# A change to a kernel

A Trainium2 kernel in raw Bass. Each change is traced through the code before it is run; then its result is given, and at the end why.

## The inputs

From the reference program:

~~~python
D_MODEL = 1024
BATCH = 1
SEQ = 256
DEPTH = 1
RET_WIDTH = D_MODEL
RET_HEADS = 8
RET_HEAD_DIM = RET_WIDTH // RET_HEADS
RET_CHUNK = 128
ROPE_BASE = 10000.0
LRU_WIDTH = D_MODEL
LRU_BLOCKS = 8
LRU_BLOCK_DIM = LRU_WIDTH // LRU_BLOCKS
LRU_C = 8.0
CONV_WIDTH = 4
MIX_WIDTH = RET_WIDTH + LRU_WIDTH
IN_SPLITS = (RET_WIDTH, 2 * RET_WIDTH, 3 * RET_WIDTH, 4 * RET_WIDTH, 4 * RET_WIDTH + LRU_WIDTH)
IN_WIDTH = 4 * RET_WIDTH + 2 * LRU_WIDTH
NORM_EPS = 1e-6
D_MIX = D_MODEL
HEAD_DIM = 64
ATTN_WIDTH = D_MIX // 2
CONV_WIDTH_2 = D_MIX // 4
POOL_WIDTH = D_MIX - ATTN_WIDTH - CONV_WIDTH_2
N_ATTN_HEADS = ATTN_WIDTH // HEAD_DIM
POOL_WINDOWS = (2, 4, 8, 16)
N_POOL_GROUPS = len(POOL_WINDOWS)
POOL_GROUP = POOL_WIDTH // N_POOL_GROUPS
CONV_K = 3
MOBA_BLOCK = 256
MOBA_TOP_K = 3
NUM_BUCKETS = 32
MAX_DISTANCE = 1024
D_FF = ((8 * D_MODEL // 3 + 255) // 256) * 256
IN_COLS = 3 * ATTN_WIDTH + 3 * CONV_WIDTH_2 + POOL_WIDTH
DEEPNORM_ALPHA = (2.0 * DEPTH) ** 0.25
def setup_inputs(seed=0):
    out = dict(first_inputs(seed))
    for name, value in second_inputs(seed + 1).items():
        if name != "x":
            out[name + "_2"] = value
    for name, value in third_inputs(seed + 2).items():
        if name != "x":
            out[name + "_3"] = value
    return out
def setup_inputs(seed=0):
    import zlib
    import numpy as np
    out = dict(_drawn_inputs(seed))
    spreads = {}
    factors = {'conv_b': 3.721,
     'gate_a_b': 8.0,
     'gate_x_b': 8.0,
     'mem_norm_3': 8.0,
     'ffn1_norm_3': 5.315,
     'xattn_norm_3': 8.0,
     'ffn2_norm_3': 5.523,
     'rwkv_w1_3': 8.0,
     'rwkv_w2_3': 8.0,
     'rwkv_a0_3': 6.872,
     'rwkv_k_k_3': 8.0,
     'rwkv_k_a_3': 5.341,
     'rwkv_ln_w_3': 6.423,
     'rwkv_ln_b_3': 8.0,
     'gmlp_v_norm_3': 33.467,
     'gmlp_b_s_3': 5.336}
    for name, (base, spread) in spreads.items():
        noise = np.random.default_rng([zlib.crc32(name.encode()), seed]).standard_normal(out[name].shape)
        drawn = base * np.exp(spread * noise) if base else spread * noise
        out[name] = __import__('jax').numpy.asarray(drawn.astype(out[name].dtype))
    for name, factor in factors.items():
        out[name] = (out[name] * factor).astype(out[name].dtype)
    return out
~~~

## The kernel

This version passes the check below. Parts that the changes do not touch are left out, as marked.

~~~python
import math
from contextlib import ExitStack
import numpy as np
import concourse.bass as bass
from concourse import mybir
F32 = mybir.dt.float32
ALU = mybir.AluOpType
ACT = mybir.ActivationFunctionType
AX = mybir.AxisListType
P = 128
T = 256
C = 1024
KB = C // P
UNITS = 6
UNIT = 2048
BANKS = 4
FF = 2816
FFI = FF // 256
# ... lines 19 to 33 stand in the diff
        unit, bank = unit + np_ + nd, bank + np_
    out["end"] = (unit, bank)
    return out
PLAN = plan()
# ... lines 38 to 126 left out
    def step(self, ins):
        self.n += 1
        ins.then_inc(self.sem, 1)
        self.eng.wait_ge(self.sem, self.n)
# ... lines 131 to 133 left out
        self.S = Sems(nc, ctx)
        def sb(name, shape):
            return ctx.enter_context(nc.sbuf_tensor("sb_" + name, shape, F32))
        self.ring = sb("ring", [P, UNITS, UNIT])
# ... lines 138 to 140 left out
        self.xn = sb("xn", [P, KB, T])
        self.sq = sb("sq", [P, KB, T])
        self.rstd = sb("rstd", [P, 512])
        self.std = sb("std", [P, 512])
        self.eps = sb("eps", [P, 4])
        self.th = sb("th", [P, 2, 512])
        self.t1 = sb("t1", [P, 2, 512])
        self.hid = sb("hid", [P, 2, 512])
        self.work = [sb(f"work{i}", [P, KB, T]) for i in range(NWORK)]
        self.small = sb("small", [P, 256])
        self.xg = self.work[6]
        self.gates = self.work[9][:, :, :].rearrange("p a b -> p (a b)")\
            .rearrange("p (g n o) -> p g n o", g=2, n=8)
        self.pad = sb("pad", [P, KB, T + 4])
        self.relb = sb("relb", [P, 8])
        self.relg = sb("relg", [8, 384])
        self.table = sb("table", [P, 8, 384])
        self.wpool = sb("wpool", [P, 2, P])
        self.ps = ctx.enter_context(nc.psum_tensor("ps", [P, 8, 512], F32))
# ... lines 160 to 164 left out
    def wait_loaded(self, eng, n, j=None):
        v = 16 * (n // UNITS + 1)
        eng.wait_ge(self.S[f"unit_loaded{n % UNITS}"], v if j is None else j * 16 + v)
    def wait_done(self, eng, n, j=None):
        v = n // UNITS + 1
        eng.wait_ge(self.S[f"unit_done{n % UNITS}"], v if j is None else j + v)
    def wait_read(self, eng, q, j=None):
        v = q // BANKS + 1
        eng.wait_ge(self.S[f"bank_read{q % BANKS}"], v if j is None else j + v)
    def bank(self, q):
        return self.ps[:, q % BANKS, :]
    def read(self, ins, q):
        ins.then_inc(self.S[f"bank_read{q % BANKS}"], 1)
# ... lines 178 to 204 left out
def norm_units(c, pe, name, k):
    n0, q0 = PLAN[name]
    first_unit(c, pe, n0, q0, c.xg, c.S["xg_ready"], 8 * GAINED.index(k))
    rms_tensor(c, pe, NK[k])
    p_unit(c, pe, n0 + 1, q0 + 1, c.xg)
    pe.wait_ge(c.S["xn_ready"], 8 * NK[k] + 8)
def d_unit(c, pe, n, x2, first, last, j=None):
    c.wait_loaded(pe, n, j)
    w = c.ring[:, n % UNITS, :].rearrange("p (k n) -> p k n", k=2)
    for m in range(KB):
        for k in range(2):
            mm = c.nc.tensor.matmul(c.ps[:, 4 + m // 2, (m % 2) * T:(m % 2) * T + T],
                                    w[:, k, m * P:m * P + P], x2(k),
                                    start=first and k == 0 and m % 2 == 0, stop=last and k == 1,
                                    skip_group_check=True)
        if last and m in (1, 3, 5):
            mm.then_inc(c.S["bank_complete"], 1)
    mm.then_inc(c.S[f"unit_done{n % UNITS}"], 1)
def rms_scalar(c, act, k, r):
    for b in range(4):
        act.wait_ge(c.S["h_ready"], 4 * r + b + 1)
        squares(c, k, b, c.h)
    rms_root(c, act, k)
# ... lines 228 to 238 left out
        mm = c.nc.tensor.matmul(c.ps[:, 4, 0:T], c.c("mean_c"), c.sq[:, b, :], start=b == 0, stop=b == KB - 1)
    mm.then_inc(c.S["mean_sq_ready"], 1)
def gain_blocks(c, b, gain, src):
    for m in (2 * b, 2 * b + 1):
        c.nc.vector.tensor_scalar(c.xg[:, m, :], src[:, m, :], c.p(*gain(m)), None, ALU.mult)\
            .then_inc(c.S["xg_ready"], 1)
# ... lines 245 to 254 left out
def rms_vector_gain(c, dve, k, gain, out, src):
    rms_recip(c, dve, k)
    for b in range(KB):
        c.nc.vector.scalar_tensor_tensor(out=out[:, b, :], in0=src[:, b, :], scalar=c.p(*gain(b)),
                                         in1=c.rstd[:, 0:T], op0=ALU.mult, op1=ALU.mult)\
            .then_inc(c.S["xn_ready"], 1)
def rescaled(c, dve, name, u, out):
    n0, q0 = PLAN[name]
    c.wait_done(dve, n0 + u)
    rstd = c.rstd[:, 0:T].rearrange("p (a t) -> p a t", a=1).to_broadcast([P, 2, T])
    c.read(c.nc.vector.tensor_tensor(out, c.bank(q0 + u).rearrange("p (m t) -> p m t", m=2), rstd, ALU.mult),
           q0 + u)
def wait_bank(c, dve, name, n, b):
    if b < 3:
        dve.wait_ge(c.S["bank_complete"], 3 * DPROJ.index(name) + b + 1)
    else:
        c.wait_done(dve, n)
def add_residual(c, dve, name, n, scale, gain=None):
    r = RESID.index(name)
    for b in range(4):
        wait_bank(c, dve, name, n, b)
        c.nc.vector.scalar_tensor_tensor(
            out=c.h[:, 2 * b:2 * b + 2, :], in0=c.ps[:, 4 + b, :].rearrange("p (m t) -> p m t", m=2),
            scalar=scale, in1=c.h[:, 2 * b:2 * b + 2, :], op0=ALU.mult, op1=ALU.add)\
            .then_inc(c.S["h_ready"], 1)
        dve.wait_ge(c.S["h_ready"], 4 * r + b + 1)
        if gain:
            gain_blocks(c, b, gain, c.h)
def gu_unit(n0, i):
    if i < 2:
        return n0 + 2 * i
    return n0 + 5 + 6 * ((i - 2) // 2) + 3 * (i % 2)
def d_unit_of(n0, i):
    if i == 0:
        return n0 + 4
# ... lines 290 to 296 stand in the diff
        p_unit(c, pe, n, q0 + 2 * i, x, j)
        p_unit(c, pe, n + 1, q0 + 2 * i + 1, x, j)
    def d(i, j=None):
# ... lines 300 to 309 stand in the diff
        gu(2, j)
        d(1, j)
        gu(3, j)
        d(2, j)
    gu(FFI - 1)
    d(FFI - 2)
    d(FFI - 1)
def ffn_loop(eng, body):
    body(0, None)
    body(1, None)
    with eng.Fori(0, (FFI - 3) // 2) as j:
# ... lines 321 to 372 stand in the diff
GAINED = [n for n in NORMS if n not in ("mem", "final")]
RESID = ["b1_out", "l0_ffn1", "rw_out", "l0_xo", "l0_ffn2",
         "l1_ffn1", "gm_out", "l1_xo", "l1_ffn2"]
HR = {name: 4 * i + 4 for i, name in enumerate(RESID)}
DPROJ = ["b1_out", "b2_out", "b2_ffn"] + RESID[1:]
def b1_scalar(c, act):
    S, nc, W = c.S, c.nc, c.work
# ... lines 380 to 383 left out
    n0, q0 = PLAN["b1_xlru"]
# ... lines 385 to 390 left out
    nc.scalar.activation(c.small[:, 8:16], c.small[:, 0:8], ACT.Exp, scale=-1.0).then_inc(S["b1_exp"], 1)
# ... lines 392 to 396 left out
        bank = c.ps[:, 6 + n % 2, :]
# ... lines 398 to 405 left out
    n0, q0 = PLAN["b1_q"]
# ... lines 407 to 413 left out
    n0, q0 = PLAN["b1_v"]
# ... lines 415 to 422 left out
    def gate(u):
# ... lines 424 to 430 left out
    for p in range(5):
# ... lines 432 to 439 left out
        if p < 4:
            act.wait_ge(S["b1_o"], p + 1)
            nc.scalar.activation(c.t1[:, 0, :], c.ps[:, 6, :], ACT.Copy).then_inc(S["b1_o_read"], 1)
# ... lines 443 to 446 left out
def b1_tensor(c, pe):
    S, nc, W = c.S, c.nc, c.work
# ... lines 449 to 451 left out
        n0, q0 = PLAN["b1_xlru"]
        p_unit(c, pe, n0 + u, q0 + u, c.xn)
    n0, q0 = PLAN["b1_q"]
    pe.wait_ge(S["con_loaded"], 16)
    def rotate(u):
# ... lines 457 to 459 left out
        nc.tensor.matmul(c.ps[:, 4 + u % 2, :], c.c("rot"), c.hid[:, u % 2, :], start=True, stop=True)\
# ... lines 461 to 467 stand in the diff
        for g in range(2):
            mm = nc.tensor.matmul(c.ps[:, 6 + n % 2, g * T:g * T + T], c.gates[:, g, n, :], W[5][:, n, :],
# ... lines 470 to 477 left out
    n0, q1 = PLAN["b1_v"]
# ... lines 479 to 525 left out
    n0, _ = PLAN["b1_out"]
    pe.wait_ge(S["b1_cen"], 4)
    pe.wait_ge(S["b1_var_read"], 4)
    for u in range(8):
        pe.wait_ge(S["b1_y"] if u < 4 else S["b1_y_lru"], u % 4 + 1)
        src = W[0] if u < 4 else W[7]
        d_unit(c, pe, n0 + u, lambda k: src[:, 2 * (u % 4) + k, :], u == 0, u == 7)
def b1_vector(c, dve, ch):
    S, nc, W = c.S, c.nc, c.work
# ... lines 535 to 560 left out
    ch.step(v.scalar_tensor_tensor(out=s[:, 40:48], in0=s[:, 40:48], scalar=2.0, in1=s[:, 16:24],
                                   op0=ALU.mult, op1=ALU.add))
# ... lines 563 to 568 left out
    def conv(b):
        _, q0 = PLAN["b1_xlru"]
# ... lines 571 to 580 left out
    def rotate(u):
        _, q0 = PLAN["b1_q"]
# ... lines 583 to 589 left out
        v.tensor_tensor(dst, dst, c.t1[:, u % 2, :], ALU.add).then_inc(S["b1_rotated"], 1)
    def decay(n):
        tmp = c.sq if n % 2 == 0 else W[8]
        e1, th, tf, e2 = (tmp[:, 2 + k, :] for k in range(4))
        dve.wait_ge(S["b1_gate_i"], n + 1)
        v.scalar_tensor_tensor(out=W[5][:, n, :], in0=tmp[:, 1, :], scalar=1.0, in1=W[5][:, n, :],
                               op0=ALU.add, op1=ALU.mult).then_inc(S["b1_ix"], 1)
        dve.wait_ge(S["b1_gate_ready"], 4 * n + 4)
        ch.step(v.scalar_tensor_tensor(out=W[6][:, n, :], in0=e1, scalar=1.0, in1=th,
                                       op0=ALU.add, op1=ALU.mult))
        ch.step(v.tensor_scalar(W[6][:, n, :], W[6][:, n, :], 1.0, None, ALU.add))
        v.scalar_tensor_tensor(out=W[7][:, n, :], in0=e2, scalar=1.0, in1=tf,
                               op0=ALU.add, op1=ALU.mult).then_inc(S["b1_gate_used"], 1)
# ... lines 603 to 610 left out
            decay(u - 5)
    for n in range(3, 8):
# ... lines 613 to 619 stand in the diff
        dve.wait_ge(S["b1_gate_tanh"], u + 1)
        c.read(v.scalar_tensor_tensor(out=dst, in0=c.th[:, u % 2, :], scalar=1.0, in1=c.bank(qg + u),
                                      op0=ALU.add, op1=ALU.mult), qg + u)
# ... lines 623 to 628 left out
        ch.step(v.scalar_tensor_tensor(out=W[0][sl], in0=W[0][sl], scalar=0.5, in1=W[9][sl],
                                       op0=ALU.mult, op1=ALU.mult))
# ... lines 631 to 672 left out
def at(v, step, j):
    return v if j is None else j * step + v
def ln_tensor(c, pe, k):
    S, mm = c.S, c.nc.tensor.matmul
# ... lines 677 to 679 left out
        ins = mm(c.ps[:, 4, 0:T], c.c("mean_c"), c.h[:, b, :], start=b == 0, stop=b == KB - 1)
# ... lines 681 to 684 left out
        ins = mm(c.ps[:, 5, 0:T], c.c("mean_c"), c.sq[:, b, :], start=b == 0, stop=b == KB - 1)
# ... lines 686 to 689 left out
    S = c.S
# ... lines 691 to 695 left out
    n0, q0 = PLAN[("mem_k", "mem_v")[k]]
# ... lines 697 to 701 left out
def ln_vector(c, dve, k, n, gain, bias, ch):
    S, v = c.S, c.nc.vector
# ... lines 704 to 716 left out
    for b in range(KB):
        dve.wait_ge(S["ln_sq"], k + 1)
        ch.step(v.scalar_tensor_tensor(out=c.h[:, b, :], in0=c.h[:, b, :], scalar=c.p(gain, b),
                                       in1=c.rstd[:, 0:T], op0=ALU.mult, op1=ALU.mult))
        v.tensor_scalar(c.h[:, b, :], c.h[:, b, :], c.p(bias, b), None, ALU.add).then_inc(S["ln_out"], 1)
# ... lines 722 to 736 left out
B2_UNITS = {1: "b2_pin", 2: "b2_cc", 4: "b2_cx", 6: "b2_cb"}
# ... lines 738 to 744 stand in the diff
    for name in ("b2_k", "b2_v"):
        n0, q0 = PLAN[name]
# ... lines 747 to 749 left out
            rms_tensor(c, pe, NK["mem"])
    pe.wait_ge(S["std_ready"], NK["mem"] + 1)
    _, qq = PLAN["b2_q"]
    pe.wait_ge(S["b2_bias_read"], 1)
    for s in range(11):
# ... lines 755 to 776 left out
        if s >= 3:
# ... lines 778 to 787 left out
            mm(c.ps[e:e + 64, 7, col:col + T], V.v[:, 0, 64 * hd:64 * hd + 64], pt[:, 0:T],
# ... lines 789 to 795 stand in the diff
    ins.then_inc(S["b2_pool_mm"], 1)
    n0, _ = PLAN["b2_out"]
# ... lines 798 to 803 left out
    pe.wait_ge(S["ln_out"], 8)
    ffn_tensor(c, pe, "b2_ffn", c.h)
    ln_tensor(c, pe, 1)
def mem_unit(c, pe, u):
    n0, q0 = PLAN["mem_k" if u < 4 else "mem_v"]
    if u == 0:
        pe.wait_ge(c.S["xn_ready"], 8 * NK["mem"] + 8)
# ... lines 811 to 817 stand in the diff
    for u in range(2, 6):
        if u == 4:
            rms_root(c, act, NK["mem"])
        c.wait_done(act, n0 + u)
        if u < 4:
            dst = (V.q if u < 2 else V.k)[:, 2 * (u % 2):2 * (u % 2) + 2, :]
            src = c.bank(q0 + u).rearrange("p (m t) -> p m t", m=2)
        else:
            dst = V.v[:, :, (u - 4) * 256:(u - 4) * 256 + 256]
            src = c.bank(q0 + u).rearrange("p (m n) -> p m n", m=2)
# ... lines 828 to 853 left out
    n0, q0 = PLAN["b2_ffn"]
    def body(i, j):
        for g in range(2):
            q = q0 + 2 * i + g
            c.wait_done(act, gu_unit(n0, i) + g, j)
            if i >= 2 and g == 0:
                c.wait_read(act, q0 + 2 * (i - 2) + 1, j)
            for m in range(2):
                blk = 2 * i + m + (22 if g == 0 else 0)
                col = lambda name, k: c.par[:, at(PCOL[name] + k, 4, j):at(PCOL[name] + k, 4, j) + 1] \
                    if j is None else c.par[:, bass.ds(at(PCOL[name] + k, 4, j), 1)]
                nc.scalar.activation(V.cv[2 * g + i % 2][:, m, :],
                                     c.bank(q)[:, m * T:m * T + T], ACT.Identity,
                                     scale=col("ffn_conv_w_2", 88 + blk), bias=col("ffn_conv_b_2", blk))\
                    .then_inc(S["b2_tap0"], 1)
        c.wait_read(act, q0 + 2 * i, j)
        nc.scalar.activation(c.th[:, i % 2, :], V.cv[i % 2].rearrange("p m t -> p (m t)"),
                             ACT.Tanh, scale=0.5).then_inc(S["b2_tanh"], 1)
    ffn_loop(act, body)
    ln_scalar(c, act, 1)
def b2_vector(c, dve, ch):
    S, nc, V = c.S, c.nc, b2_views(c)
# ... lines 876 to 879 left out
    v.tensor_tensor(c.relg[0:8, :], c.ps[0:8, 5, 0:384], c.c("future")[0:8, :], ALU.add)\
        .then_inc(S["b2_bias_read"], 1)
# ... lines 882 to 888 stand in the diff
        if i == 0:
            c.wait_read(dve, PLAN["b2_pin"][1])
        ch.step(v.tensor_copy(V.sums[i][:, :, 0:sh], src[:, :, 0:sh]))
        ch.step(v.tensor_tensor(V.sums[i][:, :, sh:T], src[:, :, sh:T], src[:, :, 0:T - sh], ALU.add))
    def pool_mixer():
# ... lines 894 to 898 left out
        v.tensor_tensor(V.pooled, V.pooled, V.pin, ALU.subtract).then_inc(S["b2_pooled"], 1)
# ... lines 900 to 951 left out
        ins = v.tensor_scalar(V.mix[:, 6 + b, :], c.ps[:, 5, b * T:b * T + T], c.p("pool_scale_2", b), None,
                              ALU.mult)
        ch.step(ins) if b == 0 else ins.then_inc(S["b2_pool"], 1)
    ln_vector(c, dve, 0, PLAN["b2_out"][0] + 3, "ln1_g_2", "ln1_b_2", ch)
    n0, q0 = PLAN["b2_ffn"]
    def body(i, j):
        for g in range(2):
            q = q0 + 2 * i + g
            for tap in (1, 2):
                for m in range(2):
                    blk = 2 * i + m + (22 if g == 0 else 0)
                    k = PCOL["ffn_conv_w_2"] + 44 * (2 - tap) + blk
                    w = c.par[:, k:k + 1] if j is None else c.par[:, bass.ds(at(k, 4, j), 1)]
                    cv = V.cv[2 * g + i % 2][:, m, tap:T]
                    if tap == 1:
                        dve.wait_ge(S["b2_tap0"], at(4 * i + 2 * g + 2, 8, j))
                    else:
                        dve.wait_ge(S["b2_tap"], at(7 * i + (4 if g else 0) + m + 1, 14, j))
                    ins = v.scalar_tensor_tensor(out=cv, in0=c.bank(q)[:, m * T:m * T + T - tap], scalar=w,
                                                 in1=cv, op0=ALU.mult, op1=ALU.add)
                    if g == 0 and tap == 2 and m == 1:
                        c.read(ins, q)
                    else:
                        ins.then_inc(S["b2_tap"], 1)
        dve.wait_ge(S["b2_tanh"], at(i + 1, 2, j))
        c.wait_read(dve, q0 + 2 * i, j)
        v.scalar_tensor_tensor(out=c.t1[:, i % 2, :], in0=c.th[:, i % 2, :], scalar=1.0,
                               in1=V.cv[i % 2].rearrange("p m t -> p (m t)"), op0=ALU.add, op1=ALU.mult)\
            .then_inc(S["b2_half"], 1)
        if i >= 2:
            c.wait_done(dve, d_unit_of(n0, i - 2), j)
        dve.wait_ge(S["b2_tap"], at(7 * i + 7, 14, j))
        dve.wait_ge(S["b2_half"], at(i + 1, 2, j))
        c.read(v.scalar_tensor_tensor(out=c.hid[:, i % 2, :], in0=c.t1[:, i % 2, :], scalar=0.5,
                                      in1=V.cv[2 + i % 2].rearrange("p m t -> p (m t)"),
                                      op0=ALU.mult, op1=ALU.mult), q0 + 2 * i + 1)
    dve.wait_ge(S["b2_o_read"], 4)
    ffn_loop(dve, body)
    ln_vector(c, dve, 1, PLAN["b2_ffn"][0] + 3 * FFI - 1, "ln2_g_2", "ln2_b_2", ch)
# ... lines 991 to 1007 stand in the diff
    norm_units(c, pe, f"l{i}_xq", f"l{i}_x")
    n0, q0 = PLAN[f"l{i}_xq"]
    for u in range(2, 4):
        p_unit(c, pe, n0 + u, q0 + u, c.xn)
    if i == 0:
        for u in range(4):
            c.wait_read(pe, PLAN["mem_k"][1] + u)
            c.wait_read(pe, PLAN["mem_v"][1] + u)
# ... lines 1016 to 1046 left out
    n0, _ = PLAN[f"l{i}_xo"]
# ... lines 1048 to 1050 left out
def xattn_scalar(c, act, i, r):
    S, nc, W = c.S, c.nc, c.work
    rms_scalar(c, act, NK[f"l{i}_x"], r)
    n0, q0 = PLAN[f"l{i}_xq"]
# ... lines 1055 to 1058 left out
    for s in range(7):
        if s < 4:
            act.wait_ge(S["x_max"], 4 * i + s + 1)
            for n in range(2):
                nc.scalar.activation(W[2][:, 2 * s + n, :], c.bank(q0 + s)[:, n * T:n * T + T], ACT.Exp,
                                     scale=1.0 / 16, bias=c.small[:, 4 * s + n:4 * s + n + 1],
# ... lines 1065 to 1081 left out
    S, W, v, m = c.S, c.work, c.nc.vector, c.small
# ... lines 1083 to 1085 left out
    _, q0 = PLAN[f"l{i}_xq"]
# ... lines 1087 to 1104 left out
    S, W, mm = c.S, c.work, c.nc.tensor.matmul
    norm_units(c, pe, "gm_u", "l1_mix")
    n1, _ = PLAN["gm_u"]
    for u in range(2, 8):
        p_unit(c, pe, n1 + u, PLAN["gm_u"][1] + u, c.xn)
    n0, q1 = PLAN["gm_v"]
# ... lines 1111 to 1124 left out
    n0, _ = PLAN["gm_out"]
# ... lines 1126 to 1130 left out
    S, nc, W = c.S, c.nc, c.work
# ... lines 1132 to 1142 left out
    n0, q0 = PLAN["gm_v"]
    for u in range(8):
        c.wait_done(act, n0 + u)
        bank = c.bank(q0 + u).rearrange("p (m n) -> p m n", m=2)
# ... lines 1147 to 1157 left out
    S, W, v, m = c.S, c.work, c.nc.vector, c.small
# ... lines 1159 to 1241 left out
        k = 12 + 12 * 4 + {"z": g, "q": 4 + g}[kind]
    return RW_VEC * n + k + 1
def rw_tensor(c, pe):
    S, nc, W, V, mm = c.S, c.nc, c.work, rw_views(c), c.nc.tensor.matmul
    tr = nc.tensor.transpose
    rms_tensor(c, pe, NK["l0_mix"])
    for i, name in enumerate(("rw_r", "rw_k", "rw_v")):
        n0, q0 = PLAN[name]
        for u in range(4):
            if u == 0:
# ... lines 1252 to 1282 left out
    _, qv = PLAN["rw_v"]
# ... lines 1284 to 1286 left out
    for src, ready in ((W[2], ("rw_z_read", 24)), (W[4], ("rw_tilde", 2)), (W[1], ("rw_pool", 1))):
# ... lines 1288 to 1304 left out
    for n in range(2):
# ... lines 1306 to 1312 left out
        for g in range(4):
            for r in range(4):
                _, e, b = rw_head(4 * g + r)
# ... lines 1316 to 1442 left out
        ins = mm(c.ps[:, b // 2, (b % 2) * T:(b % 2) * T + T], c.c("mean_h"), W[7][:, b, :],
                 start=True, stop=True)
# ... lines 1445 to 1449 left out
        ins = mm(c.ps[:, 4 + b // 2, (b % 2) * T:(b % 2) * T + T], c.c("mean_h"), W[6][:, b, :],
                 start=True, stop=True)
        if b % 2:
            ins.then_inc(S["rw_var"], 1)
    n0, _ = PLAN["rw_out"]
# ... lines 1455 to 1459 left out
    S, nc, W, V = c.S, c.nc, c.work, rw_views(c)
# ... lines 1461 to 1463 left out
        n0, q0 = PLAN[name]
# ... lines 1465 to 1530 left out
def rw_vector(c, dve, ch, gain):
    S, W, V, v = c.S, c.work, rw_views(c), c.nc.vector
# ... lines 1533 to 1539 left out
        v.tensor_tensor(c.xn[:, b, :], c.xg[:, b, :], c.rstd[:, 0:T], ALU.mult).then_inc(S["xn_ready"], 1)
# ... lines 1541 to 1547 left out
    _, qk = PLAN["rw_k"]
# ... lines 1549 to 1564 left out
    _, qr = PLAN["rw_r"]
# ... lines 1566 to 1570 left out
        ins = v.tensor_tensor(W[3][:, b, :], c.xn[:, b, :], W[3][:, b, :], ALU.subtract)
# ... lines 1572 to 1576 left out
        ch.step(v.scalar_tensor_tensor(out=W[1][:, b, :], in0=W[6][:, b, :], scalar=1.0,
                                       in1=W[1][:, b, :], op0=ALU.add, op1=ALU.mult))
# ... lines 1579 to 1588 left out
    _, qv = PLAN["rw_v"]
# ... lines 1590 to 1597 left out
    def bank(g):
        return c.ps[:, g, :].rearrange("p (r t) -> p r t", r=4)
# ... lines 1600 to 1602 left out
    for n in range(2):
# ... lines 1604 to 1641 left out
        for cc in range(2):
            ci = 2 * n + cc
            if ci < 3:
                dve.wait_ge(S["rw_s"], ci + 1)
                end = V.pend[:, :, ci:ci + 1].to_broadcast([P, 8, 64])
                ch.step(v.tensor_tensor(V.state, V.state, c.ps[:, 6, :].rearrange("p (b i) -> p b i", b=8),
                                        ALU.add))
                v.tensor_tensor(V.state, V.state, end, ALU.mult).then_inc(S["rw_state"], 1)
# ... lines 1650 to 1663 left out
    for g in range(4):
# ... lines 1665 to 1670 left out
        v.tensor_tensor(W[7][sl], W[5][sl], V.bonus[sl], ALU.add).then_inc(S["rw_out"], 1)
    add_residual(c, dve, "rw_out", PLAN["rw_out"][0] + 3, 1.0, gain)
def b3_scalar(c, act):
    for b in range(4):
# ... lines 1675 to 1681 stand in the diff
    ffn3(c, "l1_ffn1", 2)[0](act, RESID.index("l0_ffn2"))
    gmlp_scalar(c, act, RESID.index("l1_ffn1"))
    xattn_scalar(c, act, 1, RESID.index("gm_out"))
    ffn3(c, "l1_ffn2", 3)[0](act, RESID.index("l1_xo"))
# ... lines 1686 to 1692 stand in the diff
    ffn3(c, "l1_ffn1", 2)[1](pe)
    gmlp_tensor(c, pe)
    xattn_tensor(c, pe, 1)
    ffn3(c, "l1_ffn2", 3)[1](pe)
    rms_tensor(c, pe, NK["final"])
# ... lines 1698 to 1704 stand in the diff
    ffn3(c, "l0_ffn1", 0)[2](dve, ch, gain_of("mix_norm_3", 0))
    rw_vector(c, dve, ch, gain_of("xattn_norm_3", 0))
# ... lines 1707 to 1716 left out
def build(nc, x, params, consts, late_consts, stream, decay, gates, rel_bias, w_pool, bias_rows, mem, lora1,
          lora_wa, lora_g, spatial, spatial_b, out):
    with ExitStack() as ctx:
        c = Ctx(nc, ctx, None)
        S = c.S
        block = ctx.enter_context(nc.Block())
        @block.sync
        def _(sp):
            sp.dma_start(c.h[:, :, :], x).then_inc(S["x_loaded"], 16)
            sp.dma_start(c.par[:, :], params).then_inc(S["par_loaded"], 16)
            for s in range(UNITS):
                sp.dma_start(c.ring[:, s, :], stream[s]).then_inc(S[f"unit_loaded{s}"], 16)
            with sp.Fori(1, N_UNITS // UNITS) as r:
                for s in range(UNITS):
                    unit = sp.snap(r * UNITS + s)
                    sp.wait_ge(S[f"unit_done{s}"], r)
                    sp.dma_start(c.ring[:, s, :], stream[bass.ds(unit, 1)].rearrange("a p n -> (a p) n"))\
                        .then_inc(S[f"unit_loaded{s}"], 16)
            for i in range(2):
                sp.wait_ge(S["xn_ready"], 8 * len(NORMS) - 4 + 4 * i)
                sp.dma_start(out[:, 4 * i:4 * i + 4, :], c.h[:, 4 * i:4 * i + 4, :]).then_inc(S["out_stored"], 16)
            sp.wait_ge(S["out_stored"], 32)
        @block.scalar
        def _(act):
# ... lines 1741 to 1747 stand in the diff
            b3_scalar(c, act)
        @block.tensor
        def _(pe):
# ... lines 1751 to 1754 left out
        def _(dve):
            ch = Chain(dve, S["vector_step"])
            b1_vector(c, dve, ch)
            b2_vector(c, dve, ch)
            b3_vector(c, dve, ch)
# ... lines 1760 to 1773 stand in the diff
            pool.dma_start(c.table[:, :, 0:P], skewed(flat, 127 + P, P)).then_inc(S["bias_loaded"], 16)
# ... lines 1775 to 1780 stand in the diff
            pool.dma_start(V.lora_wa, lora_wa).then_inc(S["lora_loaded"], 16)
# ... lines 1782 to 1786 left out
            nc.gpsimd.tensor_tensor(W[1][:, :, :], W[1][:, :, :], V.grow, ALU.mult).then_inc(S["rw_pool"], 1)
# ... lines 1788 to 1813 stand in the diff
    a = {k: np.asarray(v) for k, v in inputs.items()}
    w1 = a["w_in"]
    cut = [w1[:, i * C:(i + 1) * C] for i in range(6)]
    units = []
    for i in (4, 0, 1, 2, 3, 5):
        units += p_units(cut[i])
    units += d_units(a["w_out"])
    w2 = a["w_in_2"][0]
# ... lines 1822 to 1837 stand in the diff
    cols = []
    for name, width in PARAMS:
# ... lines 1840 to 1870 left out
~~~

## The check

Each version is built for the chip and then run in the instruction-level simulator with its race detector on. The run must end, and the outputs must be finite and agree with the reference within bounds. A version can fail by a data race, a semaphore race, a deadlock, NaN or inf, wrong values, a read of memory that it has not written, or a refusal by the build. The simulator fills memory that was never written with NaN and refuses most reads of bytes that still belong to an earlier tile.

## Change 1, to the kernel above

~~~diff
--- before.py
+++ after.py
@@ -19,15 +19,16 @@
 EPS = 1e-6
 def plan():
     ffn = ("ffn", 2 * FFI, FFI)
+    fast = ("fast", 2, 3 * FFI - 2)
     stages = [("b1_xlru", 4, 0), ("b1_q", 4, 0), ("b1_k", 4, 0), ("b1_v", 4, 0), ("b1_gret", 4, 0),
               ("b1_glru", 4, 0), ("b1_out", 0, 8),
               ("b2_q", 2, 0), ("b2_k", 2, 0), ("b2_v", 2, 0), ("b2_pin", 1, 0), ("b2_cc", 1, 0),
               ("b2_cx", 1, 0), ("b2_cb", 1, 0), ("b2_out", 0, 4), ("mem_k", 4, 0),
-              ("b2_ffn",) + ffn[1:], ("mem_v", 4, 0), ("l0_ffn1",) + ffn[1:],
+              ("b2_ffn",) + ffn[1:], ("mem_v", 4, 0), ("l0_ffn1",) + fast[1:],
               ("rw_r", 4, 0), ("rw_k", 4, 0), ("rw_v", 4, 0), ("rw_out", 0, 4),
-              ("l0_xq", 4, 0), ("l0_xo", 0, 4), ("l0_ffn2",) + ffn[1:],
-              ("l1_ffn1",) + ffn[1:], ("gm_u", 8, 0), ("gm_v", 8, 0), ("gm_out", 0, 8),
-              ("l1_xq", 4, 0), ("l1_xo", 0, 4), ("l1_ffn2",) + ffn[1:]]
+              ("l0_xq", 4, 0), ("l0_xo", 0, 4), ("l0_ffn2",) + fast[1:],
+              ("l1_ffn1",) + fast[1:], ("gm_u", 8, 0), ("gm_v", 8, 0), ("gm_out", 0, 8),
+              ("l1_xq", 4, 0), ("l1_xo", 0, 4), ("l1_ffn2",) + fast[1:]]
     unit, bank, out = 0, 0, {}
     for name, np_, nd in stages:
         out[name] = (unit, bank)
@@ -290,7 +291,7 @@
     if i == FFI - 1:
         return n0 + 3 * FFI - 1
     return n0 + 7 + 6 * ((i - 1) // 2) + 3 * ((i - 1) % 2)
-def ffn_tensor(c, pe, name, x, norm=None):
+def ffn_tensor(c, pe, name, x):
     n0, q0 = PLAN[name]
     def gu(i, j=None):
         n = gu_unit(n0, i)
@@ -300,10 +301,7 @@
         c.wait_read(pe, q0 + 2 * i + 1, j)
         x = c.hid[:, i % 2, :].rearrange("p (m t) -> p m t", m=2)
         d_unit(c, pe, d_unit_of(n0, i), lambda k: x[:, k, :], i == 0, i == FFI - 1, j)
-    if norm:
-        norm_units(c, pe, name, norm)
-    else:
-        gu(0)
+    gu(0)
     gu(1)
     d(0)
     with pe.Fori(0, (FFI - 3) // 2) as j:
@@ -321,52 +319,200 @@
         body(2, j)
         body(3, j)
     body(FFI - 1, None)
-def swiglu_scalar(c, act, name, f):
+FAST = ["l0_ffn1", "l0_ffn2", "l1_ffn1", "l1_ffn2"]
+FAST_UNITS = 3 * FFI - 2
+FAST_OUTS = 2 * (FFI - 1) + 4
+PREPS = 3
+def spread_count(f, i=-1):
+    return 4 * ((FFI + 1) * f + i + 1)
+def prep_tile(c, z):
+    if z % PREPS < 2:
+        flat = c.table[:, :, :].rearrange("p a b -> p (a b)")[:, 1536 * (z % PREPS):1536 * (z % PREPS) + 1536]
+    else:
+        flat = c.pad[:, :, :].rearrange("p a b -> p (a b)")[:, 0:1536]
+    return flat.rearrange("p (s k n) -> p s k n", s=3, k=4)
+def quarters(c, n):
+    w = c.ring[:, n % UNITS, :].rearrange("p (k j i n) -> p k j i n", k=4, j=2, i=2)
+    return [[w[:, :, j, i, :] for j in range(2)] for i in range(2)]
+def prepare_weights(c, pool, f):
+    S, v = c.S, c.nc.gpsimd
+    n0, _ = PLAN[FAST[f]]
+    for u in range(FAST_UNITS):
+        n, z = n0 + 2 + u, FAST_UNITS * f + u
+        a, s = quarters(c, n), prep_tile(c, z)
+        c.wait_loaded(pool, n)
+        if z >= PREPS:
+            back = FAST_UNITS * ((z - PREPS) // FAST_UNITS)
+            c.wait_done(pool, PLAN[FAST[(z - PREPS) // FAST_UNITS]][0] + 2 + z - PREPS - back)
+        v.tensor_tensor(s[:, 0], a[1][0], a[1][1], ALU.add).then_inc(S["fw_ready"], 1)
+        pool.wait_ge(S["fw_ready"], 4 * z + 1)
+        v.tensor_tensor(s[:, 1], s[:, 0], a[0][0], ALU.subtract).then_inc(S["fw_ready"], 1)
+        v.tensor_tensor(a[1][0], a[0][0], a[1][0], ALU.subtract).then_inc(S["fw_ready"], 1)
+        pool.wait_ge(S["fw_ready"], 4 * z + 2)
+        v.tensor_tensor(s[:, 2], a[0][1], s[:, 1], ALU.subtract).then_inc(S["fw_ready"], 1)
+def fast_bank(c, g, b):
+    return c.ps[:, 4 + 2 * (g % 2) + b, :]
+def fast_products(c, pe, n, z, pairs, xs, ts, g, first, last, before_t=None):
+    mm = c.nc.tensor.matmul
+    w = c.ring[:, n % UNITS, :].rearrange("p (k j i n) -> p k j i n", k=4, j=2, i=2)
+    s = prep_tile(c, z)
+    left = {"p1": lambda k: w[:, k, 0, 0, :], "p2": lambda k: w[:, k, 1, 0, :], "p4": lambda k: w[:, k, 1, 1, :],
+            "p7": lambda k: w[:, k, 0, 1, :], "p5": lambda k: s[:, 0, k, :], "p6": lambda k: s[:, 1, k, :],
+            "p3": lambda k: s[:, 2, k, :]}
+    right = {"p1": lambda k: xs(k, 0, 0), "p2": lambda k: xs(k, 1, 0), "p3": lambda k: xs(k, 1, 1),
+             "p5": lambda k: ts(k, 0), "p7": lambda k: ts(k, 1), "p6": lambda k: ts(k, 2), "p4": lambda k: ts(k, 3)}
+    for b, group in enumerate((("p1", "p2", "p6", "p3"), ("p5", "p7", "p4"))):
+        for i, p in enumerate(group):
+            if p == "p6" and before_t:
+                before_t()
+            for j, k in enumerate(pairs):
+                ins = mm(fast_bank(c, g, b)[:, i * P:i * P + P], left[p](k % 4), right[p](k),
+                         start=first and i == 0 and j == 0, stop=last and j == len(pairs) - 1,
+                         skip_group_check=True)
+        if last and b == 0:
+            ins.then_inc(c.S["fast_bank0"], 1)
+    return ins
+def ffn_view(c, i):
+    return (c.work[i // 4][:, 2 * (i % 4):2 * (i % 4) + 2, :].rearrange("p j t -> p (j t)"),
+            c.work[3 + i // 4][:, 2 * (i % 4):2 * (i % 4) + 2, :].rearrange("p j t -> p (j t)"))
+def fast_tensor(c, pe, name, f):
+    S = c.S
     n0, q0 = PLAN[name]
-    def body(i, j):
+    norm_units(c, pe, name, name)
+    xt = c.work[7][:, :, :].rearrange("p a b -> p (a b)").rearrange("p (s k t) -> p s k t", s=4, k=4)
+    g = FAST_OUTS * f
+    def free(g):
+        if g >= 2:
+            pe.wait_ge(S["fast_read"], g - 1)
+    for u in range(2, 2 * FFI):
+        z = FAST_UNITS * f + u - 2
+        pe.wait_ge(S["fw_ready"], 4 * z + 4)
+        free(g)
+        fast_products(c, pe, n0 + u, z, range(4),
+                      lambda k, j, t: c.xn[:, 2 * k + j, t * P:t * P + P], lambda k, m: xt[:, m, k, :],
+                      g, True, True, (lambda: pe.wait_ge(S["spread"], spread_count(f) + 4)) if u == 2 else None)\
+            .then_inc(S[f"unit_done{(n0 + u) % UNITS}"], 1)
+        g += 1
+    hid = [ffn_view(c, i) for i in range(FFI)]
+    def h_x(k, j, t):
+        return hid[k % FFI][0][:, j * T + t * P:j * T + t * P + P]
+    def h_t(k, m):
+        return hid[k % FFI][1][:, m * P:m * P + P]
+    for u in range(FFI):
+        n, z = n0 + 2 * FFI + u, FAST_UNITS * f + 2 * FFI - 2 + u
+        pe.wait_ge(S["fw_ready"], 4 * z + 4)
+        at = 4 * u
+        while at < 4 * u + 4:
+            np_ = at // FFI
+            pairs = range(at, min(4 * u + 4, FFI * np_ + FFI))
+            if at % FFI == 0:
+                free(g)
+            if np_ == 0:
+                pe.wait_ge(S["spread"], spread_count(f, pairs[-1]) + 4)
+            end = pairs[-1] % FFI == FFI - 1
+            ins = fast_products(c, pe, n, z, pairs, h_x, h_t, g, at % FFI == 0, end)
+            if end and np_ < 3:
+                ins.then_inc(S["bank_complete"], 1)
+            g += end
+            at = pairs[-1] + 1
+        ins.then_inc(S[f"unit_done{n % UNITS}"], 1)
+def fast_scalar(c, act, name, f):
+    S, nc = c.S, c.nc
+    _, q0 = PLAN[name]
+    g = FAST_OUTS * f
+    def first(g):
+        act.wait_ge(S["fast_bank0"], g + 1)
+        nc.scalar.activation(first_product(c, g), fast_bank(c, g, 0)[:, 0:P], ACT.Copy).then_inc(S["fast_p1"], 1)
+    for i in range(FFI):
         if i == 0:
             c.wait_read(act, q0)
-            src = c.t1[:, 0, :]
         else:
-            c.wait_done(act, gu_unit(n0, i), j)
-            src = c.bank(q0 + 2 * i)
+            first(g)
+            act.wait_ge(S["fast_read"], g + 1)
         if i >= 2:
-            c.wait_read(act, q0 + 2 * (i - 2) + 1, j)
-        c.nc.scalar.activation(c.th[:, i % 2, :], src, ACT.Tanh, scale=0.5)\
-            .then_inc(c.S[f"tanh_ready{i % 2}"], 1)
-    ffn_loop(act, body)
-def tanh_count(f, i):
-    return f * ((FFI + 1) // 2 if i % 2 == 0 else FFI // 2) + i // 2 + 1
-def swiglu_vector(c, dve, name, f, ch):
+            act.wait_ge(S["spread"], spread_count(f, i - 2) + 1)
+        nc.scalar.activation(c.th[:, i % 2, :], c.t1[:, i % 2, :], ACT.Tanh, scale=0.5)\
+            .then_inc(S["tanh_ready"], 1)
+        if i:
+            first(g + 1)
+            g += 2
+    for b in range(4):
+        first(g + b)
+def first_product(c, g):
+    return (c.std, c.rstd)[g % 2][:, T:T + P]
+def fast_sum(c, dve, g, out, complete, ch):
+    v, S = c.nc.vector, c.S
+    two = c.ps[:, 4 + 2 * (g % 2):6 + 2 * (g % 2), :].rearrange("p b n -> p (b n)")
+    dve.wait_ge(S["fast_p1"], g + 1)
+    p1 = first_product(c, g).rearrange("p (a t) -> p a t", a=1).to_broadcast([P, 2, P])
+    ch.step(v.tensor_tensor(out.rearrange("p (a t) -> p a t", a=4)[:, 0:4:3, :],
+                            two[:, P:3 * P].rearrange("p (a t) -> p a t", a=2), p1, ALU.add))
+    complete()
+    u2 = out[:, 3 * P:4 * P].rearrange("p (a t) -> p a t", a=1).to_broadcast([P, 2, P])
+    ch.step(v.tensor_tensor(out[:, P:3 * P].rearrange("p (a t) -> p a t", a=2),
+                            two[:, 4 * P:6 * P].rearrange("p (a t) -> p a t", a=2), u2, ALU.add))
+    ch.step(v.tensor_tensor(out[:, 3 * P:4 * P], two[:, 4 * P:5 * P], out[:, 2 * P:3 * P], ALU.add))
+    mid = out[:, P:3 * P].rearrange("p (a t) -> p a t", a=2)
+    v.tensor_tensor(mid, two.rearrange("p (a t) -> p a t", a=8)[:, 3:7:3, :], mid, ALU.add)\
+        .then_inc(S["fast_read"], 1)
+def fast_vector(c, dve, name, f, ch):
+    S, v = c.S, c.nc.vector
     n0, q0 = PLAN[name]
-    def first(v):
-        rescaled(c, dve, name, 0, c.t1[:, 0, :].rearrange("p (m t) -> p m t", m=2))
-        c.wait_done(dve, n0 + 1)
-        rstd = c.rstd[:, 0:T].rearrange("p (a t) -> p a t", a=1).to_broadcast([P, 2, T])
-        ch.step(c.nc.vector.tensor_tensor(c.hid[:, 0, :].rearrange("p (m t) -> p m t", m=2),
-                                          c.bank(q0 + 1).rearrange("p (m t) -> p m t", m=2), rstd, ALU.mult))
-        dve.wait_ge(c.S["tanh_ready0"], v)
-        ch.step(c.nc.vector.scalar_tensor_tensor(out=c.t1[:, 0, :], in0=c.th[:, 0, :], scalar=1.0,
-                                                 in1=c.t1[:, 0, :], op0=ALU.add, op1=ALU.mult))
-        c.read(c.nc.vector.scalar_tensor_tensor(out=c.hid[:, 0, :], in0=c.t1[:, 0, :], scalar=0.5,
-                                                in1=c.hid[:, 0, :], op0=ALU.mult, op1=ALU.mult), q0 + 1)
-    def body(i, j):
-        v = tanh_count(f, i)
+    g = FAST_OUTS * f
+    x = c.xn[:, :, :].rearrange("p (k j) (h t) -> p k j h t", j=2, h=2)
+    xt = c.work[7][:, :, :].rearrange("p a b -> p (a b)").rearrange("p (s k t) -> p s k t", s=4, k=4)
+    dve.wait_ge(S["xn_ready"], 8 * NK[name] + 8)
+    b = [[x[:, :, j, h, :] for h in range(2)] for j in range(2)]
+    v.tensor_tensor(xt[:, 0], b[0][1], b[0][0], ALU.subtract).then_inc(S["spread"], 1)
+    v.tensor_tensor(xt[:, 1], b[1][1], b[0][1], ALU.subtract).then_inc(S["spread"], 1)
+    dve.wait_ge(S["spread"], spread_count(f) + 1)
+    v.tensor_tensor(xt[:, 2], b[1][1], xt[:, 0], ALU.subtract).then_inc(S["spread"], 1)
+    dve.wait_ge(S["spread"], spread_count(f) + 3)
+    v.tensor_tensor(xt[:, 3], b[1][0], xt[:, 2], ALU.subtract).then_inc(S["spread"], 1)
+    for i in range(FFI):
+        gate, up = c.t1[:, i % 2, :], c.hid[:, i % 2, :]
         if i == 0:
-            first(v)
-            return
-        dve.wait_ge(c.S[f"tanh_ready{i % 2}"], v if j is None else j + v)
-        c.read(c.nc.vector.scalar_tensor_tensor(
-            out=c.t1[:, i % 2, :], in0=c.th[:, i % 2, :], scalar=1.0, in1=c.bank(q0 + 2 * i),
-            op0=ALU.add, op1=ALU.mult), q0 + 2 * i)
-        c.wait_done(dve, gu_unit(n0, i) + 1, j)
-        if i >= 2:
-            c.wait_done(dve, d_unit_of(n0, i - 2), j)
-        c.wait_read(dve, q0 + 2 * i, j)
-        c.read(c.nc.vector.scalar_tensor_tensor(
-            out=c.hid[:, i % 2, :], in0=c.t1[:, i % 2, :], scalar=0.5, in1=c.bank(q0 + 2 * i + 1),
-            op0=ALU.mult, op1=ALU.mult), q0 + 2 * i + 1)
-    ffn_loop(dve, body)
+            rescaled(c, dve, name, 0, gate.rearrange("p (m t) -> p m t", m=2))
+            rescaled(c, dve, name, 1, up.rearrange("p (m t) -> p m t", m=2))
+            c.wait_read(dve, q0 + 1)
+        else:
+            fast_sum(c, dve, g, gate, lambda: c.wait_done(dve, n0 + 2 * i), ch)
+            fast_sum(c, dve, g + 1, up, lambda: c.wait_done(dve, n0 + 2 * i + 1), ch)
+            dve.wait_ge(S["fast_read"], g + 2)
+            g += 2
+        dve.wait_ge(S["tanh_ready"], FFI * f + i + 1)
+        ch.step(v.scalar_tensor_tensor(out=gate, in0=c.th[:, i % 2, :], scalar=1.0, in1=gate,
+                                       op0=ALU.add, op1=ALU.mult))
+        y, yt = ffn_view(c, i)
+        k = spread_count(f, i)
+        v.scalar_tensor_tensor(out=y, in0=gate, scalar=0.5, in1=up, op0=ALU.mult, op1=ALU.mult)\
+            .then_inc(S["spread"], 1)
+        dve.wait_ge(S["spread"], k + 1)
+        y4, yt4 = (t.rearrange("p (a t) -> p a t", a=4) for t in (y, yt))
+        v.tensor_tensor(yt4[:, 0:2, :], y4[:, 1:4:2, :], y4[:, 0:2, :], ALU.subtract).then_inc(S["spread"], 1)
+        dve.wait_ge(S["spread"], k + 2)
+        v.tensor_tensor(yt4[:, 2, :], y4[:, 3, :], yt4[:, 0, :], ALU.subtract).then_inc(S["spread"], 1)
+        dve.wait_ge(S["spread"], k + 3)
+        v.tensor_tensor(yt4[:, 3, :], y4[:, 2, :], yt4[:, 2, :], ALU.subtract).then_inc(S["spread"], 1)
+def fast_residual(c, dve, name, f, scale, gain, ch):
+    S, r = c.S, RESID.index(name)
+    g = FAST_OUTS * f + 2 * (FFI - 1)
+    def complete(b):
+        if b < 3:
+            dve.wait_ge(S["bank_complete"], 3 * DPROJ.index(name) + b + 1)
+        else:
+            c.wait_done(dve, PLAN[name][0] + 3 * FFI - 1)
+    for b in range(4):
+        out = c.t1[:, b % 2, :]
+        fast_sum(c, dve, g + b, out, lambda: complete(b), ch)
+        dve.wait_ge(S["fast_read"], g + b + 1)
+        c.nc.vector.scalar_tensor_tensor(
+            out=c.h[:, 2 * b:2 * b + 2, :], in0=out.rearrange("p (m t) -> p m t", m=2),
+            scalar=scale, in1=c.h[:, 2 * b:2 * b + 2, :], op0=ALU.mult, op1=ALU.add)\
+            .then_inc(S["h_ready"], 1)
+        dve.wait_ge(S["h_ready"], 4 * r + b + 1)
+        if gain:
+            gain_blocks(c, b, gain, c.h)
 NORMS = ["b1_in", "b1_out", "mem", "l0_ffn1", "l0_mix", "l0_x", "l0_ffn2",
          "l1_ffn1", "l1_mix", "l1_x", "l1_ffn2", "final"]
 NK = {name: i for i, name in enumerate(NORMS)}
@@ -461,7 +607,7 @@
             .then_inc(S["b1_rot_mm"], 1)
     def lru_gates(n):
         if n == 0:
-            pe.wait_ge(S["gates_loaded"], 16)
+            pe.wait_ge(S["decay_loaded"], 32)
         pe.wait_ge(S["b1_conv"], n + 1)
         if n >= 2:
             pe.wait_ge(S["b1_gate_i"], n - 1)
@@ -613,7 +759,7 @@
         decay(n)
     prob = c.hid[:, :, :].rearrange("p a b -> p (a b)").rearrange("p (a b) -> p a b", a=2)
     dec = c.table
-    dve.wait_ge(S["decay_loaded"], 16)
+    dve.wait_ge(S["decay_loaded"], 32)
     _, qg = PLAN["b1_gret"]
     def gate(u):
         dst = W[3 + u // 4][:, 2 * (u % 4):2 * (u % 4) + 2, :].rearrange("p a b -> p (a b)")
@@ -738,7 +884,7 @@
 def b2_tensor(c, pe):
     S, nc, V, mm = c.S, c.nc, b2_views(c), c.nc.tensor.matmul
     norm_units(c, pe, "b2_q", "b1_out")
-    pe.wait_ge(S["relb_loaded"], 16)
+    pe.wait_ge(S["relb_loaded"], 32)
     pe.wait_ge(S["rstd_ready"], NK["b1_out"] + 1)
     mm(c.ps[0:8, 5, 0:384], c.relb[0:32, :], c.c("bucket_hot")[0:32, :], start=True, stop=True)\
         .then_inc(S["b2_bias_mm"], 1)
@@ -789,7 +935,7 @@
                start=True, stop=False, skip_group_check=True)
             mm(c.ps[e:e + 64, 7, col + P:col + T], V.v[:, 1, 64 * hd:64 * hd + 64], pt[:, T:T + P],
                start=False, stop=True, skip_group_check=True).then_inc(S["b2_o"], 1)
-    pe.wait_ge(S["wpool_loaded"], 16)
+    pe.wait_ge(S["relb_loaded"], 32)
     pe.wait_ge(S["b2_pooled"], 1)
     for b in range(2):
         ins = mm(c.ps[:, 5, b * T:b * T + T], c.wpool[:, b, :], V.pooled[:, b, :], start=True, stop=True)
@@ -811,7 +957,7 @@
     p_unit(c, pe, n0 + u % 4, q0 + u % 4, c.work[7], token_major=u >= 4)
 def b2_scalar(c, act):
     S, nc, V = c.S, c.nc, b2_views(c)
-    act.wait_ge(S["mem_loaded"], 16)
+    act.wait_ge(S["late_loaded"], 16)
     for b in range(4):
         squares(c, NK["mem"], b, c.work[7])
     n0, q0 = PLAN["b2_q"]
@@ -882,7 +1028,7 @@
     c.wait_read(dve, PLAN["b2_q"][1] + 1)
     rms_vector_gain(c, dve, NK["mem"], lambda b: ("mem_norm_3", b), c.work[7], c.work[7])
     bias = c.table
-    dve.wait_ge(S["bias_loaded"], 32)
+    dve.wait_ge(S["bias_loaded"], 48)
     m = c.small
     def moving_sum(i):
         sh, src = 2 ** i, V.sums[i - 1] if i else V.pin
@@ -991,17 +1137,15 @@
 def token_view(w):
     return w[:, :, :].rearrange("p a b -> p (a b)").rearrange("p (m n) -> p m n", m=2)
 def ffn3(c, name, f):
-    k = NK[name]
-    last = PLAN[name][0] + 3 * FFI - 1
     def scalar(act, r):
-        rms_scalar(c, act, k, r)
-        swiglu_scalar(c, act, name, f)
+        rms_scalar(c, act, NK[name], r)
+        fast_scalar(c, act, name, f)
     def tensor(pe):
-        ffn_tensor(c, pe, name, c.xn, name)
+        fast_tensor(c, pe, name, f)
     def vector(dve, ch, gain):
         rms_vector(c, dve, name, c.xn)
-        swiglu_vector(c, dve, name, f, ch)
-        add_residual(c, dve, name, last, 0.5, gain)
+        fast_vector(c, dve, name, f, ch)
+        fast_residual(c, dve, name, f, 0.5, gain, ch)
     return scalar, tensor, vector
 def xattn_tensor(c, pe, i):
     S, nc, W, mm = c.S, c.nc, c.work, c.nc.tensor.matmul
@@ -1675,7 +1819,7 @@
         act.wait_ge(c.S["ln_out"], 8 + 2 * b + 2)
         squares(c, NK["l0_ffn1"], b, c.h)
     rms_root(c, act, NK["l0_ffn1"])
-    swiglu_scalar(c, act, "l0_ffn1", 0)
+    fast_scalar(c, act, "l0_ffn1", 0)
     rw_scalar(c, act, RESID.index("l0_ffn1"))
     xattn_scalar(c, act, 0, RESID.index("rw_out"))
     ffn3(c, "l0_ffn2", 1)[0](act, RESID.index("l0_xo"))
@@ -1686,7 +1830,7 @@
     rms_scalar(c, act, NK["final"], RESID.index("l1_ffn2"))
 def b3_tensor(c, pe):
     ffn3(c, "l0_ffn1", 0)[1](pe)
-    pe.wait_ge(c.S["late_loaded"], 16)
+    pe.wait_ge(c.S["late_loaded"], 32)
     rw_tensor(c, pe)
     xattn_tensor(c, pe, 0)
     ffn3(c, "l0_ffn2", 1)[1](pe)
@@ -1698,7 +1842,7 @@
 def gain_of(name, layer):
     return lambda b: (name, 8 * layer + b)
 def b3_vector(c, dve, ch):
-    dve.wait_ge(c.S["late_loaded"], 16)
+    dve.wait_ge(c.S["late_loaded"], 32)
     dve.wait_ge(c.S["ln_out"], 16)
     for b in range(4):
         gain_blocks(c, b, gain_of("ffn1_norm_3", 0), c.h)
@@ -1741,7 +1885,7 @@
             act.dma_start(c.con[:, 0:N_COMMON], consts[:, 0:N_COMMON]).then_inc(S["common_loaded"], 16)
             act.dma_start(c.con[:, N_COMMON:consts.shape[1]], consts[:, N_COMMON:]).then_inc(S["con_loaded"], 16)
             act.dma_start(c.table[:, :, :], decay).then_inc(S["decay_loaded"], 16)
-            act.dma_start(c.gates[:, :, :, :], gates).then_inc(S["gates_loaded"], 16)
+            act.dma_start(c.gates[:, :, :, :], gates).then_inc(S["decay_loaded"], 16)
             act.wait_ge(S["b1_pad"], 1)
             b1_scalar(c, act)
             b2_scalar(c, act)
@@ -1760,14 +1904,14 @@
         @block.gpsimd
         def _(pool):
             pool.dma_start(c.relb[0:32, :], rel_bias).then_inc(S["relb_loaded"], 16)
-            pool.dma_start(c.wpool[:, :, :], w_pool).then_inc(S["wpool_loaded"], 16)
+            pool.dma_start(c.wpool[:, :, :], w_pool).then_inc(S["relb_loaded"], 16)
             pool.wait_ge(S["h_ready"], HR["b1_out"])
-            pool.dma_start(c.work[7][:, :, :], mem).then_inc(S["mem_loaded"], 16)
+            pool.dma_start(c.work[7][:, :, :], mem).then_inc(S["late_loaded"], 16)
             pool.wait_ge(S["b2_bias_read"], 1)
             pool.dma_start(bias_rows.rearrange("h p y -> h p y"),
                            c.relg[0:8, :].rearrange("h (a y) -> h a y", a=1).to_broadcast([8, P, 384]))\
-                .then_inc(S["bias_stored"], 16)
-            pool.wait_ge(S["bias_stored"], 16)
+                .then_inc(S["bias_loaded"], 16)
+            pool.wait_ge(S["bias_loaded"], 16)
             pool.wait_ge(S["b1_prob"], 8)
             flat = bias_rows.rearrange("h p y -> (h p y)")
             pool.dma_start(c.table[:, :, P:384], skewed(flat, 127, T)).then_inc(S["bias_loaded"], 16)
@@ -1775,6 +1919,8 @@
             pool.wait_ge(S["b2_bias_read"], 1)
             pool.wait_ge(S["b2_pooled"], 1)
             pool.dma_start(c.con[:, N_COMMON:N_COMMON + N_LATE], late_consts).then_inc(S["late_loaded"], 16)
+            pool.wait_ge(S["ln_out"], 8)
+            prepare_weights(c, pool, 0)
             V = rw_views(c)
             pool.wait_ge(S["h_ready"], HR["l0_ffn1"])
             pool.dma_start(V.lora1, lora1).then_inc(S["lora_loaded"], 16)
@@ -1788,26 +1934,33 @@
             pool.wait_ge(S["rw_exp"], 3)
             nc.gpsimd.tensor_tensor(W[7][:, :, :], W[7][:, :, :], W[6][:, :, :], ALU.mult)\
                 .then_inc(S["rw_pool"], 1)
-            pool.wait_ge(S["h_ready"], HR["l0_xo"])
+            pool.wait_ge(S["h_ready"], HR["rw_out"])
+            prepare_weights(c, pool, 1)
+            prepare_weights(c, pool, 2)
+            pool.wait_ge(S["h_ready"], HR["l1_ffn1"])
             pool.dma_start(c.work[2][:, :, :], spatial).then_inc(S["gm_loaded"], 16)
             pool.dma_start(c.work[3][:, :, :].rearrange("p a b -> p (a b)"),
                            spatial_b.rearrange("(a n) -> a n", a=1).to_broadcast([P, 2048]))\
                 .then_inc(S["gm_loaded"], 16)
+            prepare_weights(c, pool, 3)
 def p_units(w):
     n = w.shape[1] // 256
     return [u for u in w.reshape(KB, P, n, 256).transpose(2, 1, 0, 3).reshape(n, P, UNIT)]
 def d_units(w):
     n = w.shape[0] // 256
     return [u for u in w.reshape(n, 2, P, C).transpose(0, 2, 1, 3).reshape(n, P, UNIT)]
-def ffn_units(w_in, w_out, gate_first=True):
-    g, u, d = p_units(w_in[:, :FF]), p_units(w_in[:, FF:]), d_units(w_out)
-    if not gate_first:
-        g, u = u, g
+def ffn_units(w_in, w_out):
+    u, g, d = p_units(w_in[:, :FF]), p_units(w_in[:, FF:]), d_units(w_out)
     out = [g[0], u[0], g[1], u[1], d[0]]
     for j in range((FFI - 3) // 2):
         i = 2 * j + 2
         out += [g[i], u[i], d[i - 1], g[i + 1], u[i + 1], d[i]]
     return out + [g[FFI - 1], u[FFI - 1], d[FFI - 2], d[FFI - 1]]
+def fast_units(w_in, w_out):
+    g, u = p_units(w_in[:, :FF]), p_units(w_in[:, FF:])
+    blocks = w_out.reshape(2 * FFI, P, 4, 256).transpose(2, 0, 1, 3).reshape(FFI, 8, P, 256)
+    d = [x for x in blocks.transpose(0, 2, 1, 3).reshape(FFI, P, UNIT)]
+    return [x for pair in zip(g, u) for x in pair] + d
 def kernel(**inputs):
     import concourse.bacc as bacc
     from concourse.bass_utils import run_bass_kernel_spmd as run
@@ -1822,16 +1975,16 @@
     mixers = p_units(w2)
     units += mixers[:6] + [mixers[9], mixers[7], mixers[8], mixers[6]] + d_units(a["w_out_2"][0])
     mem_units = p_units(a["mem_w_kv_3"])
-    units += mem_units[:4] + ffn_units(a["w_up_2"][0], a["w_down_2"][0], False) + mem_units[4:]
+    units += mem_units[:4] + ffn_units(a["w_up_2"][0], a["w_down_2"][0]) + mem_units[4:]
     for i in range(2):
-        units += ffn_units(a["ffn1_w_in_3"][i], a["ffn1_w_out_3"][i])
+        units += fast_units(a["ffn1_w_in_3"][i], a["ffn1_w_out_3"][i])
         if i == 0:
             units += p_units(a["rwkv_w_rkv_3"][0]) + d_units(a["rwkv_w_o_3"][0])
         else:
             uv = a["gmlp_w_uv_3"][0]
             units += p_units(uv) + d_units(a["gmlp_w_o_3"][0])
         units += p_units(a["xattn_wq_3"][i]) + d_units(a["xattn_wo_3"][i])
-        units += ffn_units(a["ffn2_w_in_3"][i], a["ffn2_w_out_3"][i])
+        units += fast_units(a["ffn2_w_in_3"][i], a["ffn2_w_out_3"][i])
     while len(units) < N_UNITS:
         units.append(np.zeros((P, UNIT), np.float32))
     arrays = {"stream": np.stack(units)}
~~~

### Trace

1. Hunks in order.
- `plan`: `fast` = 2 bank units and 31 others for the four FFN stages.
- `ffn_tensor`: the norm branch goes.
- New fast block: semaphores `fw_ready`, `fast_bank0`, `fast_p1`, `fast_read`, `spread`, `tanh_ready`; scratch in `table`, `pad`, `work[0..5]`, `work[7]`, `std`/`rstd[:, T:T+P]`; PSUM banks 4 to 7.
- `decay_loaded` 32, `relb_loaded` 32, `late_loaded` 16/32, `bias_loaded` 48: merged DMA semaphores.
- `ffn3`, `b3_scalar`: new calls.
- gpsimd: `prepare_weights` calls, spatial load moved to after `l1_ffn1`.
- Host: `fast_units`.

2. Plan size. The old FFN had 22+11 = 33 units; the new one has 2+31 = 33. Unit numbers and `N_UNITS` hold. Bank indices advance by 2 instead of 22, through the same `PLAN` on every engine. Closed.

3. Merged loads. `decay_loaded` and `relb_loaded` are waited on at the full 32, so either completion order serves. For `bias_loaded`, the store gives 16, Pool waits for it, then two table loads make 48; no partial wait overlaps two DMAs. For `late_loaded`, act waits 16 for `mem`. Could the `late_consts` DMA supply part of that 16? It is issued after `b2_pooled`. DVE reaches the pool mixer after `rms_vector_gain(... NK["mem"] ...)`, which needs the root from act's squares, taken after the wait on 16. Ordered.

4. Algebra. `quarters` gives a[i][j] = w[k,j,i]. Pool forms s0 = a10+a11, s1 = s0-a00, a10 := a00-a10, s2 = a01-s1. DVE forms T1 = b01-b00, T3 = b11-b01, T2 = b11-T1, T4 = b10-T2. `fast_sum`: out0 = p1+p2, out3 = p1+p6 = U2; then out1 = U2+p5, out2 = U2+p7; out3 = out2+p5; slice 3:7:3 takes p3 and p4, so out1 += p3 and out2 += p4. That is Winograd's form, with the sign of T4 matching the plus. Operands `p7` -> w[k,0,1] and `p2` -> w[k,1,0] agree. Closed.

5. Host down layout. `w_out` becomes (4,22,P,256), regrouped as 11 units of 8 blocks. Block np*22+2k+j is pair np*11+k. Kernel: u=0 takes pairs 0..3; u=2 takes 8..10 as np 0 and 11 as np 1; u=10 takes 40..43, np 3. `k % 4` on the global pair index gives the slot in the unit, but at u=2 the range is global 8..10 and 11, and `k % FFI` selects the hidden tile: 11 % 11 = 0. Right.

6. Accumulation flags. Each bank's first matmul (p1 or p5, first pair) has start; the other products find clear bits and overwrite, as the Trainium skill's PSUM page states for one first flag per bank. Consecutive outputs use 4/5 and 6/7, so splitting a unit across two outputs does not clear the other group. Closed.

7. Pool counts. For z: ops 4z+1 to 4z+4. Op 3 overwrites a10 after the wait on 4z+1, so op 1 has read it. Op 4 waits on 4z+2. PE waits 4z+4. Scratch z%3 is reused after `wait_done` of z-3; for z=31, the index 28 maps to FAST[0] unit 30, right. Sizes: `table` 3072 = 2*1536, `pad` 2080 >= 1536. All operands are fp32 SBUF, legal on GpSimd.

8. First scratch writes. Pool waits `ln_out` 8, after attention used the bias in `table`. `pad` is first written at z=2, whose ring slot loads only after an earlier `mem_v` unit. Whether `b2_views` or `rw_views` need `pad` across this point is in lines left out.

9. `spread`: 4 for the input plus 44 = 48 per FFN, and `spread_count` uses 4*12f. `tanh_ready` 11f+i+1. `fast_read` 24 per FFN, 20 from gate/up and 4 down. Act at i=1: first(0), wait `fast_read` 1, tanh, first(1); DVE sum 0 needs `fast_p1` 1, sum 1 needs 2. PE output 2 waits `fast_read` 1. No cycle. Last: output 23 waits `fast_read` 22, met by output 21.

10. First product copies. Act reads columns 0:P of bank 0 after `fast_bank0`, while PE writes bank 1. DVE reads bank 0 only after `fast_p1`. `std` for g is overwritten only after PE filled g, which needed `fast_read` g-1. Closed.

11. Bank 4 after an FFN. Before, `add_residual` read bank 4+b, so bank 4 was consumed before the first `h_ready`. Now the four outputs 20, 21, 22, 23 lie in 4/5, 6/7, 4/5, 6/7. Output 22 occupies bank 4 again and is read for b=2. `rms_tensor` writes `c.ps[:, 4, 0:T]` with `start=b == 0`. Does something hold it until output 22 is read?

12. Via `norm_units`: `first_unit` takes `xg_ready`, and its operand is all of `c.xg`; the last blocks are gained after `h_ready` b=3, so output 22 is read. Closed for `l0_xq`, `gm_u`, `l1_ffn1`, `l1_xq`.

13. `rw_tensor` opens with `rms_tensor(c, pe, NK["l0_mix"])`, and `b3_tensor` has `rms_tensor(c, pe, NK["final"])` right after `ffn3(c, "l1_ffn2", 3)`. No `first_unit` stands there. For "final", act's `rms_scalar` squares block pair 0 after `h_ready` 4r+1, the residual of output 20. Act had passed `first(23)`, which needs PE's output 23, which needs `fast_read` 22 for that FFN, meaning outputs up to 21 only. So pair 0 can be squared with nothing saying that output 22 was read. PE's mean matmul for b=0 then writes columns 0:256 of bank 4, while DVE still owes `two[:, P:3 * P]` of output 22 (p2 at 128:256 and p6), and p3 at 384:512 in the same bank. `late_loaded` 32 adds no order.

14. The wait inside `rms_tensor` is in lines left out. Streaming by pair in `rms_scalar` fits a wait per block; a wait for all squares would order it, since those follow `h_ready` b=3. The other accesses of that function are by block b. In real time DVE would usually be done while PE computes output 23, but no printed semaphore orders the two.

15. Moved spatial load: it writes `work[2]` and `work[3]` after `h_ready` of `l1_ffn1`, when the last down output has completed, so hidden tiles are read. Ring loading does not depend on Pool until PE needs it. Closed.

16. Weighing: arithmetic, counts and liveness close. The riskiest access is the mean-square write to bank 4 in `rw_tensor` and at "final", against DVE's pending read of output 22. The printed lines give no ordering edge; only a full wait hidden in `rms_tensor` would. The forecast is a data race in PSUM, with moderate confidence.

Verdict before the run: it fails with a data race (chance of passing: 42 in 100).

### Result

The version failed with a data race.

~~~text
PsumBankConflict: PSUM bank conflict (core 0): PE WRITE(ps) and the earlier DVE READ(ps) both use PSUM bank 4, partitions 0-31, and nothing orders them: the earlier instruction is DVE instruction #656 and engine PE is only synchronized with DVE instructions through #649.
Prior Instruction I-10897 : DVE TensorTensor wait:S[vector_step]>=237 out=[dt.float32@sb_t1_set+128:[[1024, 128], [1, 256]]] in=[dt.float32@ps_set+2432:[[4096, 128], [384, 2], [1, 128]], dt.float32@sb_t1_set+128:[[1024, 128], [1, 256]]] op=AluOpType.add  update:S[fast_read]++1
Current Instruction I-3838 :  PE Matmult wait:S[sq_ready]>=17 out=[dt.float32@ps_set+2048:[[4096, 128], [1, 256]]] in=[dt.float32@sb_sq_set:[[2048, 128], [1, 256]], dt.float32@sb_con_set+128:[[2816, 128], [1, 128]]] start_tensor_calc=True stop_tensor_calc=False tile_size=(128, 128) tile_position=(0, 0) 
~~~

## Trying a fix

Step 13 found it. DVE #656 reads `ps+2432`, the p3/p4 slice of output 22 in bank 4; the PE matmult at `ps+2048` is block 0 of `rms_tensor` for `l0_mix`. "final" shares the slip, so the wait belongs at the end of `fast_tensor`.

~~~diff
--- before.py
+++ after.py
@@ -417,4 +417,5 @@
             at = pairs[-1] + 1
         ins.then_inc(S[f"unit_done{n % UNITS}"], 1)
+    pe.wait_ge(S["fast_read"], FAST_OUTS * (f + 1))
 def fast_scalar(c, act, name, f):
     S, nc = c.S, c.nc
~~~

Each FFN raises `fast_read` 24 times, so the full count puts every DVE read of banks 4 to 7, and through `fast_p1` the ScalarE copies, before PE's next work, at `l0_mix` and at "final" alike. The four residual sums need only PE work already issued, so no cycle appears. What remains is a fault in later stages that this one hid, likeliest where `table` or `pad` scratch meets views in left-out lines. Chance of passing: 80 in 100.

The patched version passed the check.

The run confirms the missing edge; the patched version was not run on a chip. It cures the fault but adds more order than needed. `FAST_OUTS * (f + 1)` also waits for output 23 in banks 6/7, which the matmul into bank 4 does not need; a count one lower would cover output 22. It stands after all four FFNs, although by step 12 `first_unit` already gives the order after `l0_ffn2` and `l1_ffn1`. "p3/p4 slice of output 22 in bank 4": only p3 lies there, p4 in bank 5. The `l0_mix` reading rests on left-out `sq_ready` counts. The "final" site was not tested alone.

## Why change 1 failed

The rule comes from the message and from the Trainium skill's PSUM page: a PE write and a DVE read in one bank and quadrant collide even at disjoint columns. A chip would be harmed if they overlap; the first of output 22's four sums also reads columns 128 to 383 of bank 4, which the matmul partly overwrites. In the old kernel `add_residual` read bank 4 at b = 0, before the first `h_ready`.

The trace in hindsight. Step 13 decided it. It argued mainly through "final"; the message fits the same pattern at `rw_tensor`, which the trace also listed.

Step 14's open doubt is settled: the message's `sq_ready` wait, read as four counts per norm, is a wait per block pair, not for all squares. Step 12 rests on the left-out body of `first_unit`. Of its four sites only `l1_ffn1` and `gm_u` directly follow an FFN, and there the wait at the end of `fast_tensor` also orders the access, so the passing run does not test that step. Step 8 left the use of `pad` open on left-out lines; the patched version does not change it and passed the simulator. The "final" site was not reported by the failing run, but it has the same missing edge and the patched version orders it too.

To carry over. When a stage starts cycling its results through PSUM banks, recheck which result uses each bank last, and whether the next stage's first write into that bank is ordered after that read, directly or through other waits, and not only after the first block's semaphore.
